# Two-layer delta-rule and pooling mixer with memory attention and feed-forward

A Trainium2 kernel in Tile, and a series of changes to it. Each change is traced through the code, then its result is given.

The kernel runs two layers over 256 prompt and 32 sample tokens, held as sixteen 128-row blocks of 288 columns. `wchunk` loads weights by DMA and splits them into a rounded and a remainder part, and `gemm_steps` accumulates three matmuls per block pair in PSUM tiles of tag `acc`, or of `bank` where one is passed. ScalarE does squares, activations and copies, VectorE and GpSimd the elementwise work, and the projections, `attention` and the delta-rule `Unit` generators are interleaved by `drain`. Small results pass through `aux` banks, and `Norm` collects squares in one `ssum` tile that `rstd` turns into the row `rrow`. Tile orders all engines by tracked accesses and gives each tag its `bufs` slots, each taken at a tile's first write and freed after its last access.

## The inputs

The reference program's inputs, by name, type and shape:

~~~text
x_prompt: float32 [1, 256, 2048]
x_sample: float32 [8, 4, 2048]
mem_prompt: float32 [1, 256, 2048]
state_delta_S: float32 [1, 8, 12, 128, 128]
state_delta_conv: float32 [1, 8, 3, 4608]
state_pool: float32 [1, 8, 15, 1536]
cache_mem_k: float32 [2, 8, 256, 4, 128]
cache_mem_v: float32 [2, 8, 256, 4, 128]
norm_mix: float32 [2, 2048]
norm_ffn: float32 [2, 2048]
norm_mem: float32 [2, 2048]
norm_final: float32 [2048]
w_in_delta: float32 [1, 2048, 6680]
conv_w: float32 [1, 4, 4608]
a_log: float32 [1, 12]
dt_bias: float32 [1, 12]
delta_onorm: float32 [1, 128]
w_in_pool: float32 [1, 2048, 2048]
w_pool_grp: float32 [1, 4, 384, 384]
pool_scale: float32 [1, 1536]
w_mem_kv: float32 [2, 2048, 1024]
w_out: float32 [2, 2048, 2048]
w_gate_up: float32 [2, 2048, 11264]
w_down: float32 [2, 5632, 2048]
~~~

## The kernel

This version passes the check below. Parts that the changes do not touch are left out, as marked.

~~~python
from contextlib import ExitStack
import concourse.bass as bass
import concourse.tile as tile
from concourse import mybir
from concourse._compat import with_exitstack
from concourse.masks import make_identity
F32 = mybir.dt.float32
F32R = mybir.dt.float32r
I32 = mybir.dt.int32
U8 = mybir.dt.uint8
AF = mybir.ActivationFunctionType
ALU = mybir.AluOpType
AX = mybir.AxisListType
PSUM = bass.MemoryType.PSUM
P = 128
D = 2048
KT = D // P
NP = 256
NS = 32
NT = NP + NS
NS3 = 3 * NS
B = 8
TS = 4
NH = 12
NMH = 4
TOKW = 1536
QKV = 3 * TOKW
DFF = 5632
FB = DFF // P
NM = 256
PBUF = 15
WINDOWS = (2, 4, 8, 16)
EPS = 1e-6
QS = float(P) ** -0.5
NEG = -1.0e30
MAGIC = 0x5F3759DF
def KQ(n):
    return [12 + 2 * n, 13 + 2 * n, 2 * n, 2 * n + 1]
def VZ(n):
    return [24 + 2 * n, 25 + 2 * n] + ([36 + 2 * n, 37 + 2 * n] if n < 5 else [])
@with_exitstack
def body(ctx: ExitStack, tc: tile.TileContext, i: dict, o: dict):
    nc = tc.nc
    def pool(name, bufs=1, **kw):
        return ctx.enter_context(tc.tile_pool(name=name, bufs=bufs, **kw))
    cp = pool("const")
    sp = pool("small")
    apool = pool("act")
    wpool = pool("wts")
    accp = pool("acc", space=PSUM)
    auxp = pool("aux", space=PSUM)
    NA = 47
    EV = 100
    def acc():
        return accp.tile([P, 512], F32, name="acc", tag="acc", bufs=4)
    def aux():
        return auxp.tile([P, 512], F32, name="aux", tag="aux", bufs=4)
    def at(dt=F32):
        return apool.tile([P, NT], dt, name="a", tag="a", bufs=NA)
    ident = cp.tile([P, P], F32, name="ident")
    make_identity(nc, ident)
    ones = cp.tile([P, P], F32, name="ones")
    nc.gpsimd.memset(ones, 1.0)
    cols = cp.tile([P, 269], F32, name="cols")
    nc.sync.dma_start(cols[:, :112], i["cols"][:, :112])
    mixw = lambda l, k: cols[:, l * 16 + k : l * 16 + k + 1]
    ffnw = lambda l, k: cols[:, 32 + l * 16 + k : 33 + l * 16 + k]
    memw = lambda l, k: cols[:, 64 + l * 16 + k : 65 + l * 16 + k]
# ... lines 69 to 72 left out
    def small(w, tag, bufs=3, dt=F32):
        return sp.tile([P, w], dt, name=tag, tag=tag, bufs=bufs)
    def rsqrt(v, width, tag, rows=P, bufs=3):
        ii = sp.tile([P, width], I32, name=tag + "y", tag=tag + "y", bufs=bufs)[:rows]
        tt = sp.tile([P, width], F32, name=tag + "t", tag=tag + "t", bufs=bufs)[:rows]
        nc.vector.tensor_scalar(ii, v.bitcast(I32), 1, None, op0=ALU.logical_shift_right)
        nc.vector.tensor_scalar(ii, ii, -1, MAGIC, op0=ALU.mult, op1=ALU.add)
        y = ii.bitcast(F32)
        for _ in range(3):
            nc.vector.tensor_tensor(tt, y, y, op=ALU.mult)
            nc.vector.scalar_tensor_tensor(tt, tt, -0.5, v, op0=ALU.mult, op1=ALU.mult)
            nc.vector.scalar_tensor_tensor(y, tt, 1.5, y, op0=ALU.add, op1=ALU.mult)
        return y
    def wchunk(src, nk, ncols, early=300, parts=1):
        raw = wpool.tile([P, 1024], F32, name="wraw", tag="wraw", bufs=3)
        n = nk * ncols
        for p0 in range(0, n, n // parts):
            ps_ = slice(p0, p0 + n // parts)
            nc.sync.dma_start(raw[:, ps_], src[:, ps_])
        r = []
        step = 512 // ncols
        for k in range(0, nk, step):
            m = min(step, nk - k)
            n = m * ncols
            hi = wpool.tile([P, 512], F32R, name="whi", tag="whi", bufs=4)
            lo = wpool.tile([P, 512], F32R, name="wlo", tag="wlo", bufs=4)
            src = raw[:, k * ncols : k * ncols + n]
            with tc.high_priority(offset=early):
                nc.scalar.copy(hi[:, :n], src)
                nc.vector.tensor_tensor(
                    lo[:, :n], src, hi[:, :n].bitcast(F32), op=ALU.subtract
                )
            r += [
# ... lines 106 to 109 left out
    def gemm(*args, **kw):
        for _ in gemm_steps(*args, **kw):
            pass
    def gemm_steps(chunk, ncols, kt, act, on_block, ks=2, order=None, bank=None):
        nb = ncols // P
        pss = [(bank or acc)() for _ in range(nb)]
        order = order or list(range(0, kt, ks))
        for k0 in order:
            nk = min(ks, kt - k0)
            w = wchunk(chunk(k0 // ks), nk, ncols)
            last = k0 == order[-1]
            kj = [(k, j) for k in range(nk) for j in range(nb)]
            for k, j in sorted(kj, key=lambda t: t[1]) if last else kj:
                pv = pss[j][:, :NT]
                xh, xl = act(k0 + k)
                wh, wl = (t[:, j * P : (j + 1) * P] for t in w[k])
                st = k0 == order[0] and k == 0
                en = last and k == nk - 1
                nc.tensor.matmul(pv, wh, xh, start=st, stop=False)
                nc.tensor.matmul(pv, wh, xl, start=False, stop=False)
                nc.tensor.matmul(pv, wl, xh, start=False, stop=en)
                if en:
                    on_block(j, pv)
            yield
    def split(src, scale=None, hi=None, lo=None):
        hi = at(F32R) if hi is None else hi
        lo = at(F32R) if lo is None else lo
        if scale is None:
            nc.scalar.copy(hi, src)
            nc.vector.tensor_tensor(lo, src, hi.bitcast(F32), op=ALU.subtract)
        else:
            nc.scalar.activation(hi, src, AF.Copy, scale=scale)
            nc.vector.scalar_tensor_tensor(
                lo, src, scale, hi.bitcast(F32), op0=ALU.mult, op1=ALU.subtract
            )
        return hi, lo
    class Norm:
        def __init__(self):
            self.t = [None] * KT
            self.sum = None
            self.n = 0
        def square(self, src):
            if self.n == 0:
                self.sum = sp.tile([P, NT], F32, name="ssum", tag="ssum", bufs=1)
                nc.scalar.activation(self.sum, src, AF.Square)
            else:
                q = sp.tile([P, NT], F32, name="sq", tag="sq", bufs=2)
                nc.scalar.activation(q, src, AF.Square)
                nc.gpsimd.tensor_tensor(self.sum, self.sum, q, op=ALU.add)
            self.n += 1
        def add(self, k, src, wcol, square=True):
            self.t[k] = split(src, wcol)
            if square:
                self.square(src)
        def act(self, k):
            return self.t[k]
        def rstd(self):
            ps = aux()
            for t in range(3):
                rows = P if t < 2 else NS
                nc.tensor.matmul(
                    ps[:rows, t : t + 1], self.sum[:, t * P : t * P + rows], ones[:, 0:1],
                    start=True, stop=True,
                )
            return spread(token_rstd(ps))
    def token_rstd(ss):
        v = small(3, "fv")
        nc.gpsimd.memset(v, 1.0)
        for r, c in ((slice(0, P), slice(0, 2)), (slice(0, NS), slice(2, 3))):
            nc.vector.tensor_scalar(v[r, c], ss[r, c], 1.0 / D, EPS, op0=ALU.mult, op1=ALU.add)
        return rsqrt(v, 3, "c3")
    def spread(r):
        ps = aux()
        for t in range(3):
            rows = P if t < 2 else NS
            nc.tensor.matmul(
                ps[:, t * P : t * P + rows], r[:rows, t : t + 1].broadcast_to([rows, P]),
                ident[:rows, :rows], start=True, stop=True,
            )
        row = sp.tile([P, NT], F32, name="rrow", tag="rrow", bufs=1)
        nc.vector.tensor_copy(row, ps[:, :NT])
        return row
    mrs = cp.tile([P, 2], F32, name="mrs")
    def mem_loads(mp, first):
        memT = mp.tile([P, KT, NM], F32, name="memT")
        for k0, k1 in first:
            nc.sync.dma_start(memT[:, k0:k1], i["memT"][:, k0:k1])
        return memT
    def mem_kv(l, memT, part_tile, half, kt_, v_, side=lambda k: None, msum=None):
        mt = []
        pss = [[acc() for _ in range(2)] for _ in range(2)]
        for k0 in range(0, KT, 2):
            if k0 % 4 == 0:
                for k in range(k0, k0 + 4):
                    mt.append(split(memT[:, k], memw(l, k), hi=part_tile(), lo=part_tile()))
            for part in range(2):
                w = wchunk(
                    i["wkv"][l, part, k0 // 2], 2, 512, early=0 if l == 0 else 300,
                    parts=2 if l == 0 and k0 == 0 else 1,
                )
                for t in range(2):
                    for k in range(2):
                        xh = mt[k0 + k][0][:, t * P : (t + 1) * P]
                        xl = mt[k0 + k][1][:, t * P : (t + 1) * P]
                        st = k0 + k == 0
                        en = k0 + k == KT - 1
                        pv = pss[part][t]
                        nc.tensor.matmul(pv, xh, w[k][0], start=st, stop=False)
                        nc.tensor.matmul(pv, xl, w[k][0], start=False, stop=False)
                        nc.tensor.matmul(pv, xh, w[k][1], start=False, stop=en)
            side(k0)
        if l == 0:
            ps = aux()
            for t in range(2):
                nc.tensor.matmul(
                    ps[:, t : t + 1], msum[:, t * P : (t + 1) * P], ones[:, 0:1],
                    start=True, stop=True,
                )
            mss = small(2, "mss", bufs=1)
            nc.vector.tensor_scalar(mss, ps[:, :2], 1.0 / D, EPS, op0=ALU.mult, op1=ALU.add)
            nc.vector.tensor_copy(mrs, rsqrt(mss, 2, "c2", bufs=1))
        for t in range(2):
            kn = half([P, 512])
            nc.scalar.activation(kn, pss[0][t], AF.Copy, scale=mrs[:, t : t + 1])
            nc.sync.dma_start(
                o["p_mem_k"][l, 0, t * P : (t + 1) * P].rearrange("m h d -> m (h d)"), kn
            )
            ps = aux()
            for h in range(NMH):
                nc.tensor.transpose(
                    ps[:, h * P : (h + 1) * P], kn[:, h * P : (h + 1) * P], ident
                )
            nc.vector.tensor_copy(
                kt_[:, :, t * P : (t + 1) * P], ps.rearrange("p (h m) -> p h m", h=NMH)
            )
            nc.scalar.activation(v_[:, t, :], pss[1][t], AF.Copy, scale=mrs[:, t : t + 1])
            nc.sync.dma_start(
                o["p_mem_v"][l, 0, t * P : (t + 1) * P].rearrange("m h d -> m (h d)"),
                v_[:, t, :],
            )
    SHIFT = TS * (B - 1)
    pad = cp.tile([P, 2, NMH, 2 * SHIFT + TS], F32, name="pad")
    nc.gpsimd.memset(pad, 0.0)
    KT_ = cp.tile([P, NMH, NM], F32, name="KT_")
    V_ = cp.tile([P, 2, 512], F32, name="V_")
    mixer0 = ExitStack()
    kp = mixer0.enter_context(tc.tile_pool(name="masks", bufs=1))
    with tc.tile_pool(name="mem", bufs=1) as mp:
        memT = mem_loads(mp, [(0, 2), (2, 4)])
        xT = mp.tile([P, KT, NT], F32, name="xT")
        n0 = Norm()
        n0.sum = sp.tile([P, NT], F32, name="ssum", tag="ssum", bufs=1)
        msum = mp.tile([P, NM], F32, name="msum")
        def squares(src, g, n, total):
            f = lambda t: t.rearrange("p k c -> p (k c)")
            add = lambda a, b, c: nc.gpsimd.tensor_tensor(a, b, c, op=ALU.add)
            part = g % 4 == 0
            if part:
                total["s"] = mp.tile([P, 4, NT], F32, name="s4q", tag="s4q", bufs=1)
            s = f(total["s"])[:, : 4 * n]
            q = s if part else f(mp.tile([P, 4, NT], F32, name="q4", tag="q4", bufs=2))[:, : 4 * n]
            nc.scalar.activation(q, f(src[:, 4 * g : 4 * g + 4]), AF.Square)
            if not part:
                add(s, s, q)
            if g == 3:
                add(s[:, : 2 * n], s[:, : 2 * n], s[:, 2 * n :])
                add(total["out"], s[:, :n], s[:, n : 2 * n])
        msq, xsq = dict(out=msum), dict(out=n0.sum)
        def side(k0):
            if k0 < 6:
                c = slice(2 * k0 + 4, 2 * k0 + 8)
                nc.sync.dma_start(memT[:, c], i["memT"][:, c])
            if k0 == 0:
                nc.sync.dma_start(cols[:, 112:], i["cols"][:, 112:])
            if k0 >= 6:
                c = slice(4 * (k0 - 6) // 2, 4 * (k0 - 6) // 2 + 4) if k0 < 14 else slice(0, 0)
                if k0 < 14:
                    nc.sync.dma_start(xT[:, c], i["xT"][:, c])
            if k0 >= 8:
                for k in range(2 * k0 - 16, 2 * k0 - 12):
                    n0.add(k, xT[:, k], mixw(0, k), square=False)
            if 2 <= k0 < 10:
                squares(memT, (k0 - 2) // 2, NM, msq)
        mtile = lambda tag: lambda shape: mp.tile(shape, F32, name=tag, tag=tag, bufs=2)
        mpart = lambda: at(F32R)[:, :NM]
        mem_kv(0, memT, mpart, mtile("half"), KT_, V_, side, msum)
        for g in range(4):
            squares(xT, g, NT, xsq)
        def select(t, pattern, op, fill, base, cm):
            nc.gpsimd.affine_select(t, t, pattern, op, fill, base=base, channel_multiplier=cm)
        tri = kp.tile([P, P], F32, name="tri")
        nc.gpsimd.memset(tri, 1.0)
        select(tri, [[1, P]], ALU.is_ge, 0.0, 0, -1)
        blk = kp.tile([NS, B, TS], F32, name="blk")
        nc.gpsimd.memset(blk, 1.0)
        select(blk, [[-TS, B], [0, TS]], ALU.is_ge, 0.0, 0, 1)
        select(blk, [[TS, B], [0, TS]], ALU.is_ge, 0.0, TS - 1, -1)
        blk = blk.rearrange("p b t -> p (b t)")
        tri4 = kp.tile([NS, 3, NS], F32, name="tri4")
        blk3 = kp.tile([NS, 3, NS], F32, name="blk3")
        for r in range(3):
            nc.gpsimd.tensor_tensor(tri4[:, r], tri[:NS, :NS], blk, op=ALU.mult)
            nc.gpsimd.tensor_copy(blk3[:, r], blk)
        tri4_, blk3_ = (t.rearrange("p r c -> p (r c)") for t in (tri4, blk3))
        tri4 = tri4[:, 0]
        bmask = kp.tile([NS3, B], F32, name="bmask")
# ... lines 316 to 320 left out
        dmask = kp.tile([P, P], F32, name="dmask")
        nc.vector.tensor_scalar(dmask, tri, -NEG, NEG, op0=ALU.mult, op1=ALU.add)
        dmask4 = kp.tile([NS, NS], F32, name="dmask4")
        nc.vector.tensor_scalar(dmask4, tri4, -NEG, NEG, op0=ALU.mult, op1=ALU.add)
        idc = kp.tile([P, 32], F32, name="idc")
        lev = {s: kp.tile([P, 32], U8, name=f"lev{s}") for s in (1, 2, 4, 8, 16)}
# ... lines 327 to 329 left out
        for s in lev:
            nb = P // (2 * s)
            m = mp.tile([P, nb, 2, s], F32, name="lm", tag="lm", bufs=2)
# ... lines 333 to 341 left out
        wqz = kp.tile([P, 4, 160], F32, name="wqz")
        nc.gpsimd.memset(wqz, 0.0)
        idv = ident.rearrange("p (h b k t) -> p h b k t", h=2, b=B, k=2)
        selw = kp.tile([P, 2, NS3], F32, name="selw")
        selq = kp.tile([P, 2, NS], F32, name="selq")
# ... lines 347 to 353 left out
        selqT = kp.tile([NS, 2, P], F32, name="selqT")
# ... lines 355 to 358 left out
        selm = kp.tile([P, 1], F32, name="selm")
        nc.vector.tensor_reduce(selm, selq.rearrange("p h t -> p (h t)"), AX.X, ALU.add)
        nc.vector.tensor_scalar(selm, selm, -1.0, 1.0, op0=ALU.mult, op1=ALU.add)
        rs0 = n0.rstd()
    def attention(l, ys, g2, s4, ahead):
        y = ys[NH:]
        for h in range(NMH):
            ps = aux()
            pv = ps.rearrange("p (t m) -> p t m", t=2)
            for t in range(2):
                nc.tensor.matmul(
                    pv[:, t, :], y[h][:, t * P : (t + 1) * P], KT_[:, h, :], start=True, stop=True
                )
            mx = small(2, "amx")
            nc.vector.tensor_reduce(mx, pv, AX.X, ALU.max)
            nc.vector.tensor_scalar(mx, mx, -QS, None, op0=ALU.mult)
            e = g2([P, 2, NM])
            sm = small(2, "asm")
            for t in range(2):
# ... lines 378 to 386 left out
            for m in range(2):
                for t in range(2):
                    nc.tensor.transpose(
                        ptv[:, m, t * P : (t + 1) * P], e[:, t, m * P : (m + 1) * P], ident
                    )
            pT = g2([P, 2, NM])
            nc.vector.tensor_copy(pT, ptv)
            po = aux()
            for m in range(2):
                nc.tensor.matmul(
                    po[:, :NP], V_[:, m, h * P : (h + 1) * P], pT[:, m, :],
                    start=m == 0, stop=m == 1,
                )
            nc.scalar.copy(y[h][:, :NP], po[:, :NP])
            yield
        cols = lambda b: slice(SHIFT - TS * b, SHIFT - TS * b + 32)
        sc = g2([P, NM])
        loads = [("ckT", b) for b in range(B)] + [("cv", b) for b in range(B)]
        loaded = []
        def fetch():
            if loads:
                name, b = loads.pop(0)
                t = s4([P, 1024])
                nc.sync.dma_start(t, i[name][l, b])
                shape = dict(h=NMH) if name == "ckT" else dict(m=2, h=NMH)
                loaded.append(
                    t.rearrange("p (h m) -> p h m" if name == "ckT" else "p (m h d) -> p m h d", **shape)
                )
        for _ in range(ahead):
            fetch()
        for b0 in range(0, B, 2):
            ps = aux()
            for b in (b0, b0 + 1):
# ... lines 420 to 426 left out
                for h in range(NMH):
                    nc.tensor.matmul(
                        ps[32 * h : 32 * h + 32, :NM], pad[:, b % 2, h, cols(b)], ktb[:, h, :],
                        start=b == b0, stop=b != b0, tile_position=(0, 32 * h),
                    )
            if b0 == 0:
                nc.vector.tensor_copy(sc, ps[:, :NM])
            else:
                nc.vector.tensor_tensor(sc, sc, ps[:, :NM], op=ALU.add)
            yield
        mx = small(2, "amx")[:, :1]
# ... lines 438 to 446 left out
        pT = g2([P, 2, NMH, B, TS])
        nc.vector.tensor_copy(pT.rearrange("p m h b t -> p (m h b t)"), pt[:, :NM])
        av = g2([P, P])
        for b0 in range(0, B, 2):
# ... lines 451 to 471 left out
    def chain(*gens):
        for g in gens:
            yield from g
    def drain(*gens):
        live = list(gens)
        while live:
            for g in list(live):
                if next(g, live) is live:
                    live.remove(g)
    def take(g, n):
        for _ in range(n):
            next(g, None)
            yield
    def steps(g, n):
        for _ in range(n):
            next(g, None)
    y = [None] * 16
    with tc.tile_pool(name="delta", bufs=1) as dp:
        def tiles(tag, bufs):
            return lambda shape: dp.tile(shape, F32, name=tag, tag=tag, bufs=bufs)
        g2 = tiles("g", 2)
        g1 = tiles("h", 6)
        gh = tiles("q", 3)
        gp = tiles("u", 8)
        v2 = tiles("v2", 4)
        v1 = tiles("v1", 5)
        ga = tiles("ag", 2)
        s4 = tiles("s", 4)
        pair = lambda shape, name: dp.tile(shape, F32, name=name, tag=name, bufs=2)
        T3 = lambda name: dp.tile([P, 3, NH], F32, name=name)
        alog = dp.tile([P, NH], F32, name="alog")
        nc.sync.dma_start(alog, i["a_log"][0].partition_broadcast(P))
        dtb = dp.tile([P, NH], F32, name="dtb")
# ... lines 505 to 508 left out
        gends = dp.tile([P, B, NH], F32, name="gends")
        gg = T3("gg")
        rsc = dp.tile([P, 6], F32, name="rsc")
        def rates(ps):
# ... lines 513 to 515 left out
            nc.vector.tensor_tensor(
                abT[:, NP:].rearrange("p (r c) -> p r c", r=3), r3(ps[:, NP:NT]), r3(rs0[:, NP:NT]),
                op=ALU.mult,
            )
# ... lines 520 to 526 left out
            ab = dp.tile([P, 3, 2 * NH], F32, name="ab")
# ... lines 528 to 532 left out
            e = dp.tile([P, 3, 2 * NH], F32, name="abe")
# ... lines 534 to 554 left out
        def decays():
            pg = aux()
            g01 = gg[:, 0:2, :].rearrange("p t h -> p (t h)")
            g2s = gg[:NS, 2, :]
            gx = dp.tile([NS, B, NH], F32, name="gx")
            nc.vector.tensor_tensor(
                gx, g2s.unsqueeze(1).broadcast_to([NS, B, NH]),
                bmask[:NS].unsqueeze(2).broadcast_to([NS, B, NH]), op=ALU.mult,
            )
            mm = lambda out, a, b: nc.tensor.matmul(out, a, b, start=True, stop=True)
            mm(pg[:, 0:24], tri, g01)
            mm(pg[:NS3, 24:36], tri4_, g2s)
            mm(pg[:, 36:60], ones, g01)
            mm(pg[:NS3, 60:72], blk3_, g2s)
            mm(pg[:, 72:168], ones[:NS, :], gx.rearrange("p b h -> p (b h)"))
            nc.gpsimd.memset(gc[:, 2, :], 0.0)
            nc.gpsimd.memset(gend[:, 2, :], 0.0)
            nc.vector.tensor_copy(gc[:, 0:2, :].rearrange("p t h -> p (t h)"), pg[:, 0:24])
            nc.vector.tensor_copy(gc[:NS3, 2, :], pg[:NS3, 24:36])
            nc.vector.tensor_copy(gend[:, 0:2, :].rearrange("p t h -> p (t h)"), pg[:, 36:60])
            nc.vector.tensor_copy(gend[:NS3, 2, :], pg[:NS3, 60:72])
            nc.vector.tensor_tensor(gke, gend, gc, op=ALU.subtract)
            nc.scalar.activation(gam, gc, AF.Exp)
            nc.vector.tensor_scalar(ngam, gam, -1.0, None, op0=ALU.mult)
            pr = aux()
            g2h = gam[:NS, 2, :].rearrange("p (u h) -> p u h", h=2)
            for hh in range(2):
                nc.tensor.matmul(
                    pr[:, :6], selqT[:, hh, :], g2h[:, :, hh], start=hh == 0, stop=hh == 1
                )
            nc.vector.tensor_tensor(rsc, pr[:, :6], selm.broadcast_to([P, 6]), op=ALU.add)
            nc.scalar.activation(gke, gke, AF.Exp)
            nc.scalar.activation(gend, gend, AF.Exp)
            nc.scalar.activation(gends.rearrange("p b h -> p (b h)"), pg[:, 72:168], AF.Exp)
        pab = acc()
        wab = wpool.tile([P, 1024], F32, name="wraw", tag="wraw", bufs=3)
        wab = wab[:, : KT * 32].rearrange("p (k c) -> p k c", c=32)
        nc.sync.dma_start(wab, i["wab"])
        for k in range(KT):
            q = k % 4
            for n in range(2):
                nc.tensor.matmul(
                    pab[32 * q : 32 * q + 32, :NT], wab[:, k, :], n0.act(k)[n].bitcast(F32),
                    start=n == 0 and k < 4, stop=n == 1 and k >= KT - 4,
                    tile_position=(0, 32 * q),
                )
        rates(pab)
        def decay(h0):
            dt = dp.tile([P, 2, NT], F32, name="DT", tag="DT", bufs=1)
# ... lines 604 to 623 left out
        cst = dp.tile([P, 36, 27], F32, name="cst")
        nc.sync.dma_start(cst[:, :, 3:27], i["convT"])
        def project(c0, fs):
            def on_z(j, ps):
                h = fs[j] - 36
                y[h] = at()
                with tc.high_priority(offset=EV):
                    nc.vector.tensor_tensor(y[h], ps, rs0, op=ALU.mult)
                nc.scalar.activation(y[h], y[h], AF.Silu)
            def on(j, ps):
                f = fs[j]
                if f >= 36:
                    return on_z(j, ps)
                xp = dp.tile([P, 316], F32, name="xp", tag="xp", bufs=3)
                xs = xp[:, 259:315].rearrange("p (b s) -> p b s", s=7)
                s4v = lambda a: a.rearrange("p (b t) -> p b t", t=TS)
                nc.gpsimd.memset(xp[:, 0:3], 0.0)
                nc.gpsimd.tensor_copy(
                    xs[:, :, 0:3], cst[:, f, 3:27].rearrange("p (b j) -> p b j", j=3)
                )
                with tc.high_priority(offset=EV):
                    nc.vector.tensor_tensor(
                        xp[:, 3:259], ps[:, :NP], rs0[:, :NP], op=ALU.mult
                    )
                    nc.vector.tensor_tensor(
                        xs[:, :, 3:7], s4v(ps[:, NP:]), s4v(rs0[:, NP:]), op=ALU.mult
                    )
                nc.gpsimd.tensor_copy(cst[:, f, 0:3], xp[:, 256:259])
                nc.gpsimd.tensor_copy(
                    cst[:, f, 3:27].rearrange("p (b j) -> p b j", j=3), xs[:, :, 4:7]
                )
                if f >= 2 * NH:
                    c = dp.tile([P, 316], F32, name="cv", tag="cv", bufs=3)
                    cs = dp.tile([P, NS3], F32, name="cvs", tag="cvs", bufs=3)
                    conv[f] = (c, cs)
                else:
                    if f >= NH:
                        conv[f - NH] = (
                            dp.tile([P, 2, 316], F32, name="ckq", tag="ckq", bufs=4),
                            dp.tile([P, 2, NS3], F32, name="ckqs", tag="ckqs", bufs=4),
                        )
                    c, cs = (a[:, 0 if f >= NH else 1, :] for a in conv[f % NH])
                nc.scalar.activation(c[:, :312], xp[:, 0:312], AF.Copy, scale=convw(0, f))
                for q in range(1, 4):
                    nc.vector.scalar_tensor_tensor(
                        c[:, :312], xp[:, q : q + 312], convw(q, f), c[:, :312],
                        op0=ALU.mult, op1=ALU.add,
                    )
                nc.scalar.activation(
                    cs.rearrange("p (r b t) -> p r b t", r=3, b=B),
                    c[:, 259:315].rearrange("p (b s) -> p b s", s=7)[:, :, 0:4]
                    .unsqueeze(1).broadcast_to([P, 3, B, TS]),
                    AF.Silu,
                )
                nc.scalar.activation(c[:, :NP], c[:, :NP], AF.Silu)
            yield from gemm_steps(
                lambda c: i["w0"][c0 + c], len(fs) * P, KT, n0.act, on,
                ks=1024 // (len(fs) * P),
            )
        def conv_state():
            nc.sync.dma_start(o["conv"], cst)
        def project_q():
            def on(j, ps):
                y[NH + j] = at()
                with tc.high_priority(offset=EV):
                    nc.vector.tensor_tensor(y[NH + j], ps, rs0, op=ALU.mult)
            yield from gemm_steps(lambda c: i["w0"][88 + c], 512, KT, n0.act, on)
        tt = nc.vector.tensor_tensor
        gt = nc.gpsimd.tensor_tensor
        class Unit:
            def __init__(self, h0):
                self.h0 = h0
            def bc(self, a, n=P):
                return a.unsqueeze(len(a.shape)).broadcast_to(list(a.shape) + [P])
            def keys(self):
# ... lines 699 to 703 left out
                q2 = [sp.tile([P, NT], F32, name="q2", tag="sq", bufs=2) for _ in range(2)]
# ... lines 705 to 717 left out
                for n in range(6):
                    src, rows = (krf[:, n, :], P) if n < 4 else (kr_s[:, n - 4, :], NS3)
                    nc.scalar.activation(
                        sq[:rows, n % 2, :], src, AF.Square, accum_out=v[:rows, n : n + 1]
                    )
                for hh in range(2):
# ... lines 724 to 736 left out
                scal = dp.tile([P, 6, 6], F32, name="scal", tag="scal", bufs=3)
# ... lines 738 to 780 left out
                kE = dp.tile([NS3, 2, P], F32R, name="kE", tag="kE", bufs=2)
# ... lines 782 to 793 left out
                L = lambda n, a, b: la[n // 2][a, n % 2, 0, b]
                uc = dp.tile([P, 6, 32], F32, name="uc", tag="uc", bufs=2)
# ... lines 796 to 804 left out
                U = gp([P, 4, P])
# ... lines 806 to 880 left out
                T = g1([P, 4, 64])
# ... lines 882 to 897 left out
                U = U.rearrange("p (t h) i -> p t h i", t=2)
# ... lines 899 to 928 left out
            def values(self):
# ... lines 930 to 952 left out
                H = lambda a, hh: a[:, hh * P : (hh + 1) * P]
# ... lines 954 to 960 left out
                for hh in range(2):
                    s = s4([P, B, P])
                    s0.append(s)
                    nc.sync.dma_start(s, i["dS"][h0 + hh])
# ... lines 965 to 981 left out
                for hh in range(2):
                    mm(H(ps, hh), U[:, 1, hh, :], vb[:, 1, hh, :], start=True, stop=False)
                    mm(H(ps, hh), self.wk[:, hh, :], S1[:, hh, :], start=False, stop=True)
                tt(u[1], h3(ps[:, :256]), self.bc(br[:, 2:4]), op=ALU.mult)
                ps = aux()
                for hh in range(2):
                    mm(
                        H(ps[:NS3], hh), u3[:, hh].rearrange("p r c -> p (r c)"), vb_s[:, hh, :],
                        start=True, stop=False,
                    )
                    mm(H(ps[:NS3], hh), selw[:, hh], rs, start=False, stop=True)
                u_s = v1([NS, 2, P])
                osq = gh([P, P])
                uH = dp.tile([NS3, 2, P], F32R, name="uH", tag="v1", bufs=5)
# ... lines 996 to 1010 left out
                for hh in range(2):
                    mm(H(po, 2 + hh), la[1][:, hh, 1, :], u[1][:, hh, :], start=True, stop=True)
                    mm(H(pz[:NS], hh), la_s[:, hh, 1, :], u_s[:, hh, :], start=True, stop=False)
                    mm(H(pz[:NS], hh), selq[:, hh], rs, start=False, stop=True)
                on = v2([P, 4, P])
                on_s = v1([NS, 2, P])
# ... lines 1017 to 1022 left out
                for n in range(6):
                    src = H(po, n) if n < 2 else on[:, n, :] if n < 4 else H(pz[:NS], n - 4)
                    rows = P if n < 4 else NS
                    dst = on[:, n, :] if n < 2 else on_s[:, n % 2, :]
                    if 2 <= n < 4:
                        dst = osq
                    nc.scalar.activation(
                        dst[:rows], src, AF.Square, accum_out=ssq[:rows, n : n + 1]
                    )
                v = small(6, "ov")
# ... lines 1033 to 1050 left out
                for hh in range(2):
                    s = s0[hh]
                    for c in range(2):
# ... lines 1054 to 1060 left out
                        ue = dp.tile([NS3, 4, P], F32R, name="ue", tag="v2", bufs=4)
# ... lines 1062 to 1071 left out
                        sv = s[:, 4 * c : 4 * c + 4, :].rearrange("p b d -> p (b d)")
                        tt(sv, sv, ps, op=ALU.add)
                    nc.sync.dma_start(o["s_dS"][h0 + hh], s)
                    yield
            def gate(self):
                for hh in range(2):
                    yt = y[self.h0 + hh]
                    ps = aux()
                    for t in range(2):
                        nc.tensor.transpose(
                            ps[:, t * P : (t + 1) * P], self.on[:, t * 2 + hh, :], ident
                        )
                    nc.tensor.transpose(ps[:, NP:NT], self.on_s[:, hh, :], ident[:NS, :NS])
                    nc.vector.scalar_tensor_tensor(
                        yt, ps[:, :NT], onw, yt, op0=ALU.mult, op1=ALU.mult
                    )
        units = [Unit(2 * n) for n in range(6)]
        kq = lambda n: project(8 * n, KQ(n))
        vz = lambda n: project(48 + 8 * n if n < 5 else 96, VZ(n))
        att = attention(0, y, ga, tiles("ck", 3), 2)
        first = kq(0)
        steps(first, 5)
        decays()
        drain(first)
        drain(units[0].keys(), chain(vz(0), project_q(), kq(1)))
        for n in range(6):
            if n < 5:
                gem = [vz(n + 1)] + ([kq(n + 2)] if n < 4 else [])
                side = take(att, 20 if n == 4 else 4) if n >= 1 else iter(())
                drain(units[n].values(), units[n + 1].keys(), side, chain(*gem))
            else:
                conv_state()
                drain(units[n].values(), project(100, [46, 47]))
            units[n].gate()
    mixer0.close()
    xpool = pool("x")
    x4 = [xpool.tile([P, 4, NT], F32, name=f"x{g}") for g in range(4)]
    for g in range(4):
        nc.sync.dma_start(x4[g], i["xT"][:, 4 * g : 4 * g + 4])
    x = [x4[k // 4][:, k % 4] for k in range(KT)]
    def out_proj(l, order, after, ys=None):
        ys = {} if ys is None else ys
        for c in order:
            for k in (2 * c, 2 * c + 1):
                if y[k] is not None:
                    ys[k] = split(y[k])
        for g in range(4):
            def on(j, ps):
                k = 4 * g + j
                nc.vector.tensor_tensor(x[k], x[k], ps, op=ALU.add)
                after(k)
            yield from gemm_steps(
                lambda c: i["wout"][l, g, c], 512, KT, lambda k: ys[k], on,
                order=[2 * c for c in order],
            )
    def ffn(l, nrm, fp, nbuf, after):
        rs = None
        bt = lambda dt=F32: fp.tile([P, NT], dt, name="b", tag="b", bufs=nbuf)
        for f0, f1 in ((0, 24), (24, FB)):
            hs = []
            for g in range(f0, f1, 4):
                sg = []
                def on_gate(j, ps):
                    t = bt()
                    sg.append(t)
                    nc.vector.tensor_tensor(t, ps, rs, op=ALU.mult)
                    nc.scalar.activation(t, t, AF.Silu)
                    nc.gpsimd.tensor_tensor(t, t, rs, op=ALU.mult)
                def on_up(j, ps):
                    t = sg[j]
                    nc.vector.tensor_tensor(t, ps, t, op=ALU.mult)
                    al = at if len(hs) < 7 else bt
                    hs.append(split(t, hi=al(F32R), lo=al(F32R)))
                gate = gemm_steps(lambda c: i["wgu"][l, g // 4, c], 512, KT, nrm.act, on_gate)
                if rs is None:
                    steps(gate, 6)
                    rs = nrm.rstd()
                drain(gate)
                gemm(lambda c: i["wgu"][l, 11 + g // 4, c], 512, KT, nrm.act, on_up)
            for g in range(4):
                def on(j, ps):
                    k = 4 * g + j
                    nc.vector.tensor_tensor(x[k], x[k], ps, op=ALU.add)
                    if f1 == FB:
                        after(k)
# ... lines 1157 to 1159 left out
    with tc.tile_pool(name="ffn0", bufs=1) as fp:
        n1 = Norm()
        drain(out_proj(0, (0, 1, 2, 3, 4, 6, 7, 5), lambda k: n1.add(k, x[k], ffnw(0, k))))
        n2 = Norm()
        ffn(0, n1, fp, 60, lambda k: n2.add(k, x[k], mixw(1, k)))
    with tc.tile_pool(name="mix1", bufs=1) as qp:
        def tiles(tag, bufs):
            return lambda shape: qp.tile(shape, F32, name=tag, tag=tag, bufs=bufs)
        g2 = tiles("g", 6)
        ga = tiles("ag", 3)
        s4 = tiles("s", 5)
        UPW = PBUF + NP + B * (PBUF + TS)
        corr = {}
        for w in WINDOWS:
            corr[w] = qp.tile([P, w - 1], F32, name=f"corr{w}")
            for t in range(w - 1):
                nc.gpsimd.memset(corr[w][:, t : t + 1], float(w) / (t + 1))
        hist = qp.tile([P, NH, B, PBUF], F32, name="hist")
        nc.sync.dma_start(hist.rearrange("p f b r -> p f (b r)"), i["poolT"])
        st = qp.tile([P, NH, PBUF * (B + 1)], F32, name="pst")
        def on_q(j, ps):
            y[NH + j] = at()
            nc.vector.tensor_tensor(y[NH + j], ps, rs1, op=ALU.mult)
        memT = mem_loads(qp, [(4 * g, 4 * g + 4) for g in range(4)])
        queries = gemm_steps(lambda c: i["w1q"][c], 512, KT, n2.act, on_q)
        steps(queries, 6)
        rs1 = n2.rstd()
        drain(queries)
        dk = lambda: qp.tile([P, NT], F32R, name="dk", tag="dk", bufs=12)
        parts = iter([mpart, lambda: dk()[:, :NM]] * KT)
        mem_kv(1, memT, lambda: next(parts)(), g2, KT_, V_)
        att = attention(1, y, ga, s4, 3)
        ds_ = [None] * NH
        ys = {}
        def project_u(g):
            def on(j, ps):
                f = 3 * g + j
                up = qp.tile([P, UPW + 1], F32, name="up", tag="up", bufs=5)
# ... lines 1198 to 1212 left out
                while step < w:
                    nx = qp.tile([P, UPW + 1], F32, name="ws", tag="ws", bufs=5)
# ... lines 1215 to 1222 left out
                d = qp.tile([P, NT], F32, name="dd", tag="dd", bufs=2)
# ... lines 1224 to 1231 left out
                ds_[f] = split(d, hi=dk(), lo=dk())
            yield from gemm_steps(lambda c: i["w1u"][g, c], 384, KT, n2.act, on)
        def group(g, bank):
            def on(j, ps):
                f = 3 * g + j
                if bank is aux:
                    ys[f] = split(ps, psc[:, f : f + 1])
                else:
                    y[f] = at()
                    nc.scalar.activation(y[f], ps, AF.Copy, scale=psc[:, f : f + 1])
            yield from gemm_steps(
                lambda c: i["wgrp"][g, c], 384, 3, lambda k: ds_[3 * g + k], on, ks=1, bank=bank
            )
        def slowly(g):
            for _ in g:
                yield
                yield
                yield
        y[:NH] = [None] * NH
        drain(
# ... lines 1252 to 1254 left out
            ),
            slowly(att),
        )
        n3 = Norm()
# ... lines 1259 to 1267 left out
    with tc.tile_pool(name="ffn1", bufs=1) as fp:
        nf = Norm()
        yb = [fp.tile([P, 4, NT], F32, name=f"yb{g}") for g in range(4)]
        def final(k):
            nf.square(x[k])
            nc.scalar.activation(yb[k // 4][:, k % 4], x[k], AF.Copy, scale=finw(k))
        ffn(1, n3, fp, 50, final)
# ... lines 1275 to 1281 left out
def arrange(a):
    import numpy as _np
    def blocks(t, n=P):
        t = _np.moveaxis(t, -1, 0)
        return _np.moveaxis(t.reshape(-1, n, *t.shape[1:]), 1, 0)
    def chunks(w, cols, ks):
        w = w[:, cols]
        n = w.shape[1]
        return w.reshape(-1, ks, P, n).transpose(0, 2, 1, 3).reshape(-1, P, ks * n)
# ... lines 1291 to 1294 left out
    w0 = [chunks(W0, heads(KQ(n)), 2) for n in range(6)]
    w0 += [chunks(W0, heads(VZ(n)), 2) for n in range(5)]
    w0 += [chunks(W0, span(z0, 512), 2)]
    w0 += [chunks(W0, heads(VZ(5)), 4), chunks(W0, heads([46, 47]), 4)]
    x = _np.concatenate([a["x_prompt"][0], a["x_sample"].reshape(NS, D)], axis=0)
    vec = lambda t: t.reshape(-1, P)
    cols = [a["norm_mix"], a["norm_ffn"], a["norm_mem"], a["norm_final"], a["conv_w"][0],
            a["pool_scale"][0], a["delta_onorm"][0]]
    r = {
        "xT": blocks(x),
        "memT": blocks(a["mem_prompt"][0]),
        "cols": _np.concatenate([vec(t) for t in cols], axis=0).T,
        "convT": blocks(a["state_delta_conv"][0].reshape(B * 3, QKV)),
# ... lines 1308 to 1314 left out
        "w0": _np.concatenate(w0, axis=0),
        "wab": chunks(W0, span(QKV + TOKW, 32), KT)[0].reshape(P, KT, 32),
        "w1q": chunks(W1, span(TOKW, 512), 2),
        "w1u": _np.stack([chunks(W1, span(384 * g, 384), 2) for g in range(4)]),
# ... lines 1319 to 1329 left out
_OUTS = [
    ("yT", (P, KT, NT)),
    ("p_dS", (6, P, 2, P)),
    ("conv", (P, 36, 27)),
    ("pool", (P, NH, PBUF * (B + 1))),
    ("p_mem_k", (2, 1, NM, NMH, P)),
    ("p_mem_v", (2, 1, NM, NMH, P)),
    ("s_dS", (NH, P, B, P)),
]
# ... lines 1339 to 1354 left out
def kernel(**inputs):
# ... lines 1356 to 1358 left out
    nc = _bacc.Bacc(
        "TRN2", target_bir_lowering=False, num_devices=1, dynamic_dma_scratch_size=1024
    )
    arrays, ins, outs = {}, {}, {}
    for name, a in arrange({k: _np.asarray(v) for k, v in inputs.items()}).items():
        arrays[f"in_{name}_dram"] = a
        ins[name] = nc.dram_tensor(
            f"in_{name}_dram", a.shape, mybir.dt.from_np(a.dtype), kind="ExternalInput"
        ).ap()
    for n, (name, shape) in enumerate(_OUTS):
        outs[name] = nc.dram_tensor(f"out_{n}_dram", shape, F32, kind="ExternalOutput").ap()
# ... lines 1370 to 1374 left out
~~~

## The check

Each version is built for the chip and then run in the instruction-level simulator with its race detector on. The run must end, and the outputs must be finite and agree with the reference within bounds. A version can fail by a data race (a PSUM bank conflict among them), a semaphore race, a deadlock, NaN or inf, wrong values, a read of memory that it has not written, or a refusal by the build. The simulator fills memory that was never written with NaN and refuses most reads of bytes that still belong to an earlier tile. Tile gives a tile its slot at its first write; tiles of one tag take their slots in the order in which the code first writes them, while other ready work may be reordered; a deadlock over slots is found when the kernel is built.

## Change 1, to the kernel above

~~~diff
--- before.py
+++ after.py
@@ -195,7 +195,7 @@
         for k0, k1 in first:
             nc.sync.dma_start(memT[:, k0:k1], i["memT"][:, k0:k1])
         return memT
-    def mem_kv(l, memT, part_tile, half, kt_, v_, side=lambda k: None, msum=None):
+    def mem_kv(l, memT, part_tile, half, kt_, v_, side=lambda k: None):
         mt = []
         pss = [[acc() for _ in range(2)] for _ in range(2)]
         for k0 in range(0, KT, 2):
@@ -219,6 +219,12 @@
                         nc.tensor.matmul(pv, xh, w[k][1], start=False, stop=en)
             side(k0)
         if l == 0:
+            msum = sp.tile([P, NT], F32, name="rrow", tag="rrow", bufs=1)[:, :NM]
+            nc.scalar.activation(msum, memT[:, 0], AF.Square)
+            for k in range(1, KT):
+                q = sp.tile([P, NT], F32, name="sq", tag="sq", bufs=2)[:, :NM]
+                nc.scalar.activation(q, memT[:, k], AF.Square)
+                nc.gpsimd.tensor_tensor(msum, msum, q, op=ALU.add)
             ps = aux()
             for t in range(2):
                 nc.tensor.matmul(
@@ -287,14 +293,10 @@
                     nc.sync.dma_start(xT[:, c], i["xT"][:, c])
             if k0 >= 8:
                 for k in range(2 * k0 - 16, 2 * k0 - 12):
-                    n0.add(k, xT[:, k], mixw(0, k), square=False)
-            if 2 <= k0 < 10:
-                squares(memT, (k0 - 2) // 2, NM, msq)
+                    n0.add(k, xT[:, k], mixw(0, k))
         mtile = lambda tag: lambda shape: mp.tile(shape, F32, name=tag, tag=tag, bufs=2)
         mpart = lambda: at(F32R)[:, :NM]
-        mem_kv(0, memT, mpart, mtile("half"), KT_, V_, side, msum)
-        for g in range(4):
-            squares(xT, g, NT, xsq)
+        mem_kv(0, memT, mpart, mtile("half"), KT_, V_, side)
         def select(t, pattern, op, fill, base, cm):
             nc.gpsimd.affine_select(t, t, pattern, op, fill, base=base, channel_multiplier=cm)
         tri = kp.tile([P, P], F32, name="tri")
~~~

The change drops `squares`' calls, squares `xT` through `n0.add` instead, and builds `msum` inside `mem_kv` after its loop in a tile of tag `rrow`, using `sq` tiles. Two things are to be checked: whether `n0.sum`, as `Norm.square` rebinds it, gets the single `ssum` slot and sums all sixteen blocks, and whether `msum` is last read before `spread` needs the `rrow` slot.

`side` calls `n0.add(k, xT[:, k], mixw(0, k))` at `k0` 8, 10, 12 and 14, for `k` 0-3, 4-7, 8-11 and 12-15. The matching `xT` quarters are loaded at `k0` 6, 8, 10 and 12. At `self.n == 0`, `square` binds a new `ssum` tile and writes all 288 columns; fifteen later calls each add a `sq` tile. The preset tile has lost its writer, the `squares` call, so it takes no slot. The one slot therefore goes to the tile that `rstd` reads, with sixteen blocks in it.

`memT` gets blocks 0-3 before the loop and 4-15 from `side` at `k0` 0, 2 and 4. After the loop one square and fifteen adds fill the 256 columns of `msum`, and two matmuls into `aux` read them last. The next `rrow` tile is `row` in `spread`, reached through `rs0 = n0.rstd()` after `mem_kv`. It waits for those two matmuls, which need `memT`, `sq` slots, an `aux` bank and `ones`, and never `row`. The wait ends, and `mss` comes from the complete sum.

Verdict: it passes the check.

Result: the version passed the check.

## Change 2, on top of change 1

~~~diff
--- before.py
+++ after.py
@@ -219,7 +219,7 @@
                         nc.tensor.matmul(pv, xh, w[k][1], start=False, stop=en)
             side(k0)
         if l == 0:
-            msum = sp.tile([P, NT], F32, name="rrow", tag="rrow", bufs=1)[:, :NM]
+            msum = sp.tile([P, NT], F32, name="ssum", tag="ssum", bufs=1)[:, :NM]
             nc.scalar.activation(msum, memT[:, 0], AF.Square)
             for k in range(1, KT):
                 q = sp.tile([P, NT], F32, name="sq", tag="sq", bufs=2)[:, :NM]
@@ -264,23 +264,6 @@
         memT = mem_loads(mp, [(0, 2), (2, 4)])
         xT = mp.tile([P, KT, NT], F32, name="xT")
         n0 = Norm()
-        n0.sum = sp.tile([P, NT], F32, name="ssum", tag="ssum", bufs=1)
-        msum = mp.tile([P, NM], F32, name="msum")
-        def squares(src, g, n, total):
-            f = lambda t: t.rearrange("p k c -> p (k c)")
-            add = lambda a, b, c: nc.gpsimd.tensor_tensor(a, b, c, op=ALU.add)
-            part = g % 4 == 0
-            if part:
-                total["s"] = mp.tile([P, 4, NT], F32, name="s4q", tag="s4q", bufs=1)
-            s = f(total["s"])[:, : 4 * n]
-            q = s if part else f(mp.tile([P, 4, NT], F32, name="q4", tag="q4", bufs=2))[:, : 4 * n]
-            nc.scalar.activation(q, f(src[:, 4 * g : 4 * g + 4]), AF.Square)
-            if not part:
-                add(s, s, q)
-            if g == 3:
-                add(s[:, : 2 * n], s[:, : 2 * n], s[:, 2 * n :])
-                add(total["out"], s[:, :n], s[:, n : 2 * n])
-        msq, xsq = dict(out=msum), dict(out=n0.sum)
         def side(k0):
             if k0 < 6:
                 c = slice(2 * k0 + 4, 2 * k0 + 8)
~~~

The change moves `msum` in `mem_kv` from tag `rrow` to tag `ssum`, and deletes the preset `n0.sum`, the outer `msum` and `squares` with its dictionaries. Two things are to be checked: whether `n0.sum` is bound by `Norm.square` before `n0.rstd` reads it, and whether the one `ssum` slot can serve both `n0.sum` and `msum` in the order of their first writes and last reads.

`Norm.__init__` sets `self.sum = None`. The first `n0.add` stands in `side(8)`, where `self.n == 0` makes `square` bind a tile of tag `ssum`, and `rs0 = n0.rstd()` comes after the whole of `mem_kv`. The name is bound when it is read.

That tag has `bufs=1`. `n0.sum` takes the slot inside the loop, and its last reads are the three matmuls of `rstd`. `nc.scalar.activation(msum, memT[:, 0], AF.Square)` follows the loop and needs the same slot. The matmuls of `rstd` write their own `ps = aux()`, and `mem_kv` writes three `aux` tiles earlier in the code: one for the sums of `msum`, two for the transposes of `kn`. Tiles of one tag are first written in code order, and the first of these three is first written by a matmul that reads `msum`.

So `msum` waits for the slot of `n0.sum`, that slot for `rstd`, `rstd` for the earlier `aux` tile, and that tile for `msum`. Behind it two squares fill both `sq` slots, and the four `acc` tiles of `pss` wait for `mrs`.

Verdict: it deadlocks.

Result: the version deadlocked.

~~~text
DeadlockException: Deadlock detected!
Tile ssq_4985 (needed by I-4986, InstMemset from kernel.py::691) is waiting for a slot of tag 'ssq' (without tag= or offset=, a tile's tag is its name) of pool 'small' (bufs=3); all of that tag's slots are held by ssq_1337, ssq_2617, ssq_3753.
Tile oss_6568 (needed by I-6569, InstMemset from kernel.py::1007) is waiting for a slot of tag 'oss' (without tag= or offset=, a tile's tag is its name) of pool 'small' (bufs=3); all of that tag's slots are held by oss_2886, oss_4094, oss_5325.
Tile fv_23316 (needed by I-23317, InstMemset from kernel.py::177) is waiting for a slot of tag 'fv' (without tag= or offset=, a tile's tag is its name) of pool 'small' (bufs=3); all of that tag's slots are held by fv_19607, fv_832, fv_9903.
[cut]
~~~

## Change 3, on top of change 1

This one passes the check and is taken as given; a later change starts from it.

~~~diff
--- before.py
+++ after.py
@@ -264,23 +264,6 @@
         memT = mem_loads(mp, [(0, 2), (2, 4)])
         xT = mp.tile([P, KT, NT], F32, name="xT")
         n0 = Norm()
-        n0.sum = sp.tile([P, NT], F32, name="ssum", tag="ssum", bufs=1)
-        msum = mp.tile([P, NM], F32, name="msum")
-        def squares(src, g, n, total):
-            f = lambda t: t.rearrange("p k c -> p (k c)")
-            add = lambda a, b, c: nc.gpsimd.tensor_tensor(a, b, c, op=ALU.add)
-            part = g % 4 == 0
-            if part:
-                total["s"] = mp.tile([P, 4, NT], F32, name="s4q", tag="s4q", bufs=1)
-            s = f(total["s"])[:, : 4 * n]
-            q = s if part else f(mp.tile([P, 4, NT], F32, name="q4", tag="q4", bufs=2))[:, : 4 * n]
-            nc.scalar.activation(q, f(src[:, 4 * g : 4 * g + 4]), AF.Square)
-            if not part:
-                add(s, s, q)
-            if g == 3:
-                add(s[:, : 2 * n], s[:, : 2 * n], s[:, 2 * n :])
-                add(total["out"], s[:, :n], s[:, n : 2 * n])
-        msq, xsq = dict(out=msum), dict(out=n0.sum)
         def side(k0):
             if k0 < 6:
                 c = slice(2 * k0 + 4, 2 * k0 + 8)
@@ -1090,7 +1073,7 @@
         units = [Unit(2 * n) for n in range(6)]
         kq = lambda n: project(8 * n, KQ(n))
         vz = lambda n: project(48 + 8 * n if n < 5 else 96, VZ(n))
-        att = attention(0, y, ga, tiles("ck", 3), 2)
+        att = attention(0, y, ga, s4, 2)
         first = kq(0)
         steps(first, 5)
         decays()
~~~

## Change 4, on top of change 3

~~~diff
--- before.py
+++ after.py
@@ -1072,7 +1072,7 @@
                     )
         units = [Unit(2 * n) for n in range(6)]
         kq = lambda n: project(8 * n, KQ(n))
-        vz = lambda n: project(48 + 8 * n if n < 5 else 96, VZ(n))
+        vz = lambda n: project(48 + 8 * n, VZ(n))
         att = attention(0, y, ga, s4, 2)
         first = kq(0)
         steps(first, 5)
~~~

The change makes `vz` compute its first chunk as `48 + 8 * n` for every `n`, dropping the separate start of 96. Two things are to be checked: whether the `i["w0"]` chunks that `vz(5)` reads are those that `arrange` packs for `VZ(5)`, and whether their row and column layout matches the `ks` that `project` passes to `gemm_steps`.

`arrange` concatenates `w0` along axis 0, over sixteen row blocks. With `ks` 2 each `chunks` call gives eight entries: `KQ(0)` to `KQ(5)` fill 0-47, `VZ(0)` to `VZ(4)` fill 48-87, and `span(z0, 512)` fills 88-95. `heads(VZ(5))`, packed with `ks` 4, fills 96-99. At `n == 4`, `gem = [vz(n + 1)]` runs `vz(5)`, which now starts at 48 + 40 = 88. Those entries are the ones `project_q` reads with `i["w0"][88 + c]`, the query weights.

`VZ(5)` is `[34, 35]`, so `project` passes 256 columns and `ks` 1024 // 256 = 4, and reads entries 88-91. Each holds two row blocks of 512 columns. Since 2 * 512 = 4 * 256, the transfer fits `raw` and the build accepts it. `gemm_steps` then multiplies activation block 1 by columns 256-511, which still belong to row block 0.

Both the weights and their layout are wrong. Blocks 34 and 35 of `cst`, sent to `o["conv"]`, and the value inputs of heads 10 and 11 are computed from them, so the outputs differ from the reference.

Verdict: it gives wrong values.

Result: the version gave wrong values.

~~~text
output 0 (1, 256, 2048): relative error 4.913e-01 (under 2e-2 is asked for); farthest at (0, 127, 991): 15.674898147583008 for -9.625093460083008
output 1 (8, 4, 2048): relative error 3.967e-01 (under 2e-2 is asked for); farthest at (3, 3, 1986): -10.814456939697266 for 8.931466102600098
output 2 (1, 1, 12, 128, 128): relative error 4.159e-01 (under 2e-2 is asked for); farthest at (0, 0, 10, 43, 124): 1.5071969032287598 for -0.0757768303155899
output 3 (1, 1, 3, 4608): relative error 3.384e-01 (under 2e-2 is asked for); farthest at (0, 0, 2, 4500): -4.019372463226318 for 1.0430898666381836
output 4 (1, 1, 15, 1536): relative error 3.421e-01 (under 2e-2 is asked for); farthest at (0, 0, 14, 1376): -0.5101929306983948 for 1.012038230895996
[cut]
~~~

## Change 5, on top of change 1

~~~diff
--- before.py
+++ after.py
@@ -219,7 +219,7 @@
                         nc.tensor.matmul(pv, xh, w[k][1], start=False, stop=en)
             side(k0)
         if l == 0:
-            msum = sp.tile([P, NT], F32, name="rrow", tag="rrow", bufs=1)[:, :NM]
+            msum = sp.tile([P, NT], F32, name="ssum", tag="ssum", bufs=1)[:, :NM]
             nc.scalar.activation(msum, memT[:, 0], AF.Square)
             for k in range(1, KT):
                 q = sp.tile([P, NT], F32, name="sq", tag="sq", bufs=2)[:, :NM]
@@ -1089,8 +1089,8 @@
                     )
         units = [Unit(2 * n) for n in range(6)]
         kq = lambda n: project(8 * n, KQ(n))
-        vz = lambda n: project(48 + 8 * n if n < 5 else 96, VZ(n))
-        att = attention(0, y, ga, tiles("ck", 3), 2)
+        vz = lambda n: project(48 + 8 * n, VZ(n))
+        att = attention(0, y, ga, s4, 2)
         first = kq(0)
         steps(first, 5)
         decays()
~~~

The change moves `msum` in `mem_kv` to tag `ssum`, starts every `vz` at chunk `48 + 8 * n`, and gives the first `attention` the `s4` allocator. Two things are to be checked: whether the single `ssum` slot is free of `n0.sum` when `msum` is first written, and whether `vz(5)` reads the `i["w0"]` chunks that `arrange` packs for `VZ(5)`.

`n0.sum` and `msum` now share tag `ssum` with `bufs=1`. The preset tile is never written and takes no slot; the tile bound by `Norm.square` in `side(8)` does, inside the loop. Its last reads are the three matmuls of `n0.rstd()`, after `mem_kv`. The first write of `msum`, `nc.scalar.activation(msum, memT[:, 0], AF.Square)`, comes between, while the one slot is held.

Those three matmuls write an `aux` tile. Tiles of one tag are first written in code order, and `mem_kv` has an earlier `ps = aux()` whose first write is the matmul on `msum[:, t * P : (t + 1) * P]`. So `msum` waits for `rstd`, `rstd` for that `aux` tile, and that tile for `msum`. Both `sq` slots fill with squares whose adds need `msum`, and the four `acc` tiles of `pss` wait for `mrs`.

`vz(5)` is a second fault: it starts at 48 + 40 = 88, where `arrange` puts `span(z0, 512)`, while `VZ(5)` lies at 96-99. That would give wrong values at run time, but the slot deadlock is found first, during the build.

Verdict: it deadlocks.

Result: the version deadlocked.

~~~text
DeadlockException: Deadlock detected!
Tile ssq_4987 (needed by I-4988, InstMemset from kernel.py::708) is waiting for a slot of tag 'ssq' (without tag= or offset=, a tile's tag is its name) of pool 'small' (bufs=3); all of that tag's slots are held by ssq_1339, ssq_2619, ssq_3755.
Tile oss_6570 (needed by I-6571, InstMemset from kernel.py::1024) is waiting for a slot of tag 'oss' (without tag= or offset=, a tile's tag is its name) of pool 'small' (bufs=3); all of that tag's slots are held by oss_2888, oss_4096, oss_5327.
Tile fv_23318 (needed by I-23319, InstMemset from kernel.py::177) is waiting for a slot of tag 'fv' (without tag= or offset=, a tile's tag is its name) of pool 'small' (bufs=3); all of that tag's slots are held by fv_19609, fv_834, fv_9905.
[cut]
~~~
